# A change to a kernel

A Trainium2 kernel in raw Bass. Each change is traced through the code before it is run; then its result is given, and at the end why.

## The inputs

From the reference program:

~~~python
D_MODEL = 1024
BATCH = 1
SEQ = 256
DEPTH = 2
N_EVEN = (DEPTH + 1) // 2
N_ODD = DEPTH // 2
ROPE_THETA = 10000.0
NORM_EPS = 1e-6
MLA_HEADS = 8
MLA_Q_LORA = 384
MLA_KV_LORA = 256
MLA_NOPE = 64
MLA_ROPE = 32
MLA_V = 64
ATTN_Q_BLOCK = 128
MOBA_HEADS = 8
MOBA_HEAD_DIM = 64
MOBA_BLOCK = 256
MOBA_TOPK = 3
MOBA_Q_CHUNK = 32
MOBA_QKV = 3 * MOBA_HEADS * MOBA_HEAD_DIM
SPLIT_POINTS = (MLA_Q_LORA, MLA_Q_LORA + MLA_KV_LORA, MLA_Q_LORA + MLA_KV_LORA + MLA_ROPE)
D_IN_PROJ = MLA_Q_LORA + MLA_KV_LORA + MLA_ROPE + MOBA_QKV
D_MIX = MLA_HEADS * MLA_V + MOBA_HEADS * MOBA_HEAD_DIM
CONV_WIDTH = 31
PEER_HEADS = 8
PEER_N_KEYS = 128
PEER_N_EXPERTS = PEER_N_KEYS * PEER_N_KEYS
PEER_D_KEY = 256
PEER_D_HALF = PEER_D_KEY // 2
PEER_TOPK = 16
PEER_TOKEN_CHUNK = 128
kernel_name = "hybrid_mla_moba_conformer_peer"
~~~

The reference program's inputs, by name, type and shape:

~~~text
x: float32 [1, 256, 1024]
positions: int32 [1, 256]
norm_mix: float32 [2, 1024]
norm_ffn: float32 [2, 1024]
norm_final: float32 [1024]
attn_w_in: float32 [1, 1024, 2208]
mla_q_norm: float32 [1, 384]
mla_w_uq: float32 [1, 384, 768]
mla_kv_norm: float32 [1, 256]
mla_w_ukv: float32 [1, 256, 1024]
attn_w_out: float32 [1, 1024, 1024]
conv_w_in: float32 [1, 1024, 2048]
conv_b_in: float32 [1, 2048]
conv_w_dw: float32 [1, 31, 1024]
conv_b_dw: float32 [1, 1024]
conv_ln_g: float32 [1, 1024]
conv_ln_b: float32 [1, 1024]
conv_w_out: float32 [1, 1024, 1024]
conv_b_out: float32 [1, 1024]
peer_w_q: float32 [2, 1024, 2048]
peer_subkeys: float32 [2, 8, 2, 128, 128]
peer_u: float32 [2, 16384, 1024]
peer_v: float32 [2, 16384, 1024]
~~~

## The kernel

This version passes the check below. Parts that the changes do not touch are left out, as marked.

~~~python
from contextlib import ExitStack
import numpy as np
import concourse.bass as bass
from concourse import mybir
P = 128
SEQ, D = 256, 1024
TILES = SEQ // P
KD = D // P
LAYERS = 2
EPS = 1e-6
THETA = 10000.0
HEADS = 8
Q_LORA, KV_LORA, NOPE, ROPE, VD = 384, 256, 64, 32, 64
QK = NOPE + ROPE
HD = 64
MOBA = HEADS * HD
OFF_KV, OFF_ROPE = Q_LORA, Q_LORA + KV_LORA
OFF_MQ = OFF_ROPE + ROPE
OFF_MK, OFF_MV = OFF_MQ + MOBA, OFF_MQ + 2 * MOBA
D_IN = OFF_MQ + 3 * MOBA
NQ = HEADS * QK
TAPS = 31
KEYS, TOPK, HALF = 128, 16, 128
# ... lines 24 to 26 left out
CHUNK = 512
PROJ_CHUNKS = [(n, min(CHUNK, D_IN - n)) for n in range(0, D_IN, CHUNK)]
ATTN_HEADS = 2 * HEADS
QT = 32
QUAD = P // QT
GROUPS = P // QT
PER_GROUP = HEADS // QUAD
ROUNDS = GROUPS * PER_GROUP
# ... lines 35 to 37 left out
RING = 7
WTS = 4
DQ = D // QUAD
C_MIX = 0
C_BIN = C_MIX + LAYERS * KD
C_BDW = C_BIN + 2 * KD
C_LNG = C_BDW + KD
C_LNB = C_LNG + KD
C_QN = C_LNB + KD
C_KVN = C_QN + Q_LORA // P
C_TAPS = C_KVN + KV_LORA // P
COLS = C_TAPS + KD * TAPS
K_ID, K_IOTA = 0, P
# ... lines 51 to 57 stand in the diff
PAIRS = ATTN_HEADS // 2
J_OT2 = J_HEAD + 3 * PAIRS
J_W = J_OT2 + 2
N_MIX = J_W + 2
J_GLU, J_ACC, J_Z, J_CW = 2, 2 + KD, 4 + KD, 6 + KD
# ... lines 63 to 75 stand in the diff
NORM_AT.append(NORM_AT[PHASES - 1] + N_NORM)
# ... lines 77 to 83 stand in the diff
    return EARLY_Q + 1 + H + sum(H >= (t + 2) * HEADS for t in range(TILES))
def head_place(H):
    p, h = divmod(H, HEADS)
# ... lines 87 to 98 left out
def head_no(H):
    return HEAD_ORDER[H // HEADS][H % HEADS]
def head_at(H):
    return divmod(head_no(H) if H < HEADS else H % HEADS, QUAD)
def bank_no(j):
    if j >= PEER:
        return BANKS + (j - PEER) // 1000
    return j % BANKS if j < SECOND else BANKS + (j - SECOND) % BANKS
# ... lines 107 to 110 left out
HEAD_W = KD * 2 * HALF + 2 * KEYS
HEAD_A, HEAD_K = KD // 2 * 2 * HALF, KD * 2 * HALF
STAYED_K = 6
OUT_HEADS = [2, 4, 6, 8, 10, 12, 14]
# ... lines 115 to 138 left out
def build(nc, x_in, pos_in, cols_in, const_in, mask_in, w_in, w_uq, w_ukv, w_out, c_in, c_out, c_bout,
          heads_in, gains_in, table, out):
    f32, bf16, i32, u32 = mybir.dt.float32, mybir.dt.bfloat16, mybir.dt.int32, mybir.dt.uint32
    ALU, ACT, AX = mybir.AluOpType, mybir.ActivationFunctionType, mybir.AxisListType
    ctx = ExitStack()
    with ctx:
        def sb(name, words, dt=f32):
            return ctx.enter_context(nc.sbuf_tensor(name, [P, words], dt))
        def sem(name):
            return ctx.enter_context(nc.semaphore(name))
        ident = sb("ident", P)
        ident16 = sb("ident16", P, bf16)
        ident32 = sb("ident32", QT)
        rep = sb("rep", GROUPS * P)
        mask16 = sb("mask16", SEQ, bf16)
# ... lines 154 to 160 left out
        head = sb("head", HEAD_W)
        ring = sb("ring", RING * 2 * D + ROUNDS * 2 * KEYS)
        def xt(t):
            return x[:, t * D:(t + 1) * D]
        def row(b):
            return ring[:, b * 2 * D:(b + 1) * 2 * D]
        def scores_of(r, part_=slice(0, P)):
            return ring[part_, RING * 2 * D + r * 2 * KEYS:RING * 2 * D + (r + 1) * 2 * KEYS]
        xn = xns[:, 0:D]
        xnr = [xns[:, D:2 * D], xns[:, 2 * D:3 * D]]
        hT_ = hT[:, :].rearrange("p (k t) -> p k t", k=KD)
        xnT = hT_
        wq_, skT = head[:, 0:HEAD_K].rearrange("p (k n) -> p k n", k=KD), head[:, HEAD_K:HEAD_W]
        win_ = [ring[:, WIN_AT[n // w] * w * KD:(WIN_AT[n // w] + 1) * w * KD].rearrange("p (k n) -> p k n", k=KD) if w == CHUNK
                else xns[:, 0:w * KD].rearrange("p (k n) -> p k n", k=KD) for n, w in PROJ_CHUNKS]
        size = dict(uq=3 * NQ, ukv=2 * D, wout=KD * D, proj=TILES * D_IN, vmla=TILES * MOBA, qT=HEADS * P,
                    mqT=HEADS // 2 * P, kT=HEADS * SEQ, mkT=HEADS // 2 * SEQ, pp=4 * SEQ, o=D, sums=2 * ATTN_HEADS)
        conv_size = dict(cin=KD * 2 * D, cout=KD * CHUNK, uT=KD * (TAPS - 1 + SEQ), acc=D, v=D)
        arena = sb("arena", max(sum(size.values()), sum(conv_size.values())))
        at, part = 0, {}
# ... lines 181 to 189 left out
        wout = part["wout"].rearrange("p (k n) -> p k n", n=D)
        proj = [part["proj"][:, t * D_IN:(t + 1) * D_IN] for t in range(TILES)]
        vmla = [part["vmla"][:, t * MOBA:(t + 1) * MOBA] for t in range(TILES)]
        qT = part["qT"].rearrange("p (h t) -> p h t", h=HEADS)
        mqT = part["mqT"].rearrange("p (h t) -> p h t", h=HEADS // 2)
        kT = part["kT"].rearrange("p (h t) -> p h t", h=HEADS)
        mkT = part["mkT"].rearrange("p (h t) -> p h t", h=HEADS // 2)
        kfull = part["pp"][:, 0:NQ].rearrange("p (h d) -> p h d", h=HEADS)
        rtmp = [part[k][:, NQ:NQ + 256] for k in ("pp", "o")]
        pb = [part["pp"][:, i * SEQ:(i + 1) * SEQ] for i in range(2)]
        pT = [part["pp"][:, (2 + i) * SEQ:(3 + i) * SEQ].rearrange("p (k t) -> p k t", k=TILES) for i in range(2)]
        pb2 = part["pp"][:, 0:2 * SEQ]
        pT2 = part["pp"][:, 2 * SEQ:4 * SEQ]
        o = part["o"]
        qsb = o[:, 0:NQ]
        hT2_ = xnr[1].rearrange("p (k t) -> p k t", k=KD)
        hTs = [hT_, hT2_]
        cTs = [hT_, hT2_]
        cin = part["cin"].rearrange("p (j k n) -> p j k n", j=4, k=KD)
        kept = part["cin"][:, 0:(HEADS - 1) * HEAD_W]
        cout = part["cout"].rearrange("p (k n) -> p k n", k=KD)
        uT = part["uT"].rearrange("p (c t) -> p c t", c=KD)
        acc = part["acc"].rearrange("p (c t) -> p c t", c=KD)
        cbias = part["acc"]
        v = part["v"]
# ... lines 215 to 218 left out
        eq = sb("eq", 4 * P)
# ... lines 220 to 233 left out
        gident = sb("gident", TOPK * QT)
        dot = sb("dot", TOPK)
        gel = sb("gel", TOPK)
        wts = sb("wts", WTS * QT)
        small = sb("small", 16)
        smalli = sb("smalli", 2, i32)
        posi, posf = sel[:, 0:TILES].bitcast(i32), sel[:, TILES:2 * TILES]
# ... lines 241 to 267 stand in the diff
        spsum = ctx.enter_context(nc.psum_tensor("spsum", [P, CHUNK], f32))
        banks = [ctx.enter_context(nc.psum_tensor(f"bank{b}", [P, CHUNK], f32)) for b in range(BANKS)]
        banks += [qpsum, tpsum, spsum]
        def y_of(G, j):
            return ypsum[j * QT:(j + 1) * QT, G % 2 * CHUNK:G % 2 * CHUNK + DQ]
        ident_in, consts_in = sem("ident_in"), sem("consts_in")
        early_in = sem("early_in")
        first_in = [sem(f"first_in{H}") for H in range(HEADS)]
        x_loaded = [sem(f"x_loaded{t}") for t in range(TILES)]
        win_in = [sem(f"win_in{n}") for n in range(len(PROJ_CHUNKS))]
        uq_in, ukv_in, wout_in = sem("uq_in"), sem("ukv_in"), sem("wout_in")
        head_a_in, head_b_in, keys_in, kept_in = sem("head_a_in"), sem("head_b_in"), sem("keys_in"), sem("kept_in")
        gain_in = sem("gain_in")
        cin_in = [sem(f"cin_in{j}") for j in range(4)]
        cout_a_in, cout_b_in, cbias_in = sem("cout_a_in"), sem("cout_b_in"), sem("cbias_in")
        out_sent = sem("out_sent")
        bank_full = [sem(f"bank_full{b}") for b in range(2 * BANKS)]
        bank_free = [sem(f"bank_free{b}") for b in range(2 * BANKS)]
# ... lines 286 to 292 stand in the diff
        head_taken, cout_taken = sem("head_taken"), sem("cout_taken")
        routed = sem("routed")
        best_ready, exp_ready, gates_ready = sem("best_ready"), sem("exp_ready"), sem("gates_ready")
        dot_ready, wts_ready = sem("dot_ready"), sem("wts_ready")
        ring_free, settled = sem("ring_free"), sem("settled")
        row_in = [sem(f"row_in{b}") for b in range(RING)]
        y_taken, final_ready, id_ready = sem("y_taken"), sem("final_ready"), sem("id_ready")
        def full(eng, j):
            eng.wait_ge(bank_full[bank_no(j)], turn_no(j) + 1)
        def emptied(eng, j):
            eng.wait_ge(bank_free[bank_no(j)], turn_no(j) + 1)
# ... lines 304 to 307 left out
        def held(eng, signal, count):
            if count > 0:
                eng.wait_ge(signal, count)
        def settle(eng):
            eng.sem_inc(settled, 1)
        class Own:
            def __init__(self, eng, signal):
                self.eng, self.sem, self.n = eng, signal, 0
            def did(self, ins):
                ins.then_inc(self.sem, 1)
                self.n += 1
            def wait(self, back=0):
                self.eng.wait_ge(self.sem, self.n - back)
# ... lines 321 to 326 left out
        @block.sync
        def _(sp):
            sp.dma_start(ident[:, :], const_in[:, K_ID:K_ID + P]).then_inc(ident_in, 16)
# ... lines 330 to 337 stand in the diff
            sp.dma_start(part["wout"], w_out[:, :]).then_inc(wout_in, 16)
            def load_gain(p):
                n = min(p // TILES, LAYERS)
                if p == 0:
# ... lines 342 to 358 stand in the diff
            def load_piece(H, from_, to, signal):
                at_ = head_no(H) * HEAD_W
                sp.dma_start(head[:, from_:to], heads_in[H // (TILES * HEADS)][:, at_ + from_:at_ + to]).then_inc(signal, 16)
# ... lines 362 to 374 left out
            def load_conv_out(n):
                t, i = (0, n) if n < 2 else (1, 1)
                at_ = out_half(t, i) * CHUNK * KD
# ... lines 378 to 380 left out
                sp.dma_start(part["cout"][:, 0:m], c_out[:, at_:at_ + m]).then_inc(cout_a_in, 16)
                if n:
                    full(sp, CONV_AT[n - 1] + J_CW)
                sp.dma_start(part["cout"][:, m:2 * m], c_out[:, at_ + m:at_ + 2 * m]).then_inc(cout_b_in, 16)
            def load_conv_bias(t):
                full(sp, CONV_AT[t] + J_ACC)
                full(sp, CONV_AT[t] + J_ACC + 1)
# ... lines 388 to 427 stand in the diff
                full(sp, s_job(before))
                load_first_keys(H)
            for p in range(PHASES):
                if p == 2:
                    full(sp, CONV_AT[1] + J_GLU + KD - 1)
                    for h in range(HEADS - 1):
                        sp.dma_start(kept[:, h * HEAD_W:(h + 1) * HEAD_W],
                                     heads_in[1][:, h * HEAD_W:(h + 1) * HEAD_W]).then_inc(kept_in, 16)
                full(sp, rep_jobs(p * GROUPS + 3)[1])
                load_gain(p + 1)
                if p == 0:
                    n = KD * 2 * 256
                    sp.wait_ge(x_mixed, TILES)
                    for j in range(3):
                        sp.dma_start(part["cin"][:, j * n:(j + 1) * n], c_in[:, j * n:(j + 1) * n]).then_inc(cin_in[j], 16)
# ... lines 443 to 447 left out
                    sp.dma_start(part["cin"][:, 3 * n:4 * n], c_in[:, 3 * n:4 * n]).then_inc(cin_in[3], 16)
# ... lines 449 to 460 left out
        def _(pool):
            pool.sem_inc(ring_free, RING)
            for n in range(ALL_SLOTS):
                R, k = divmod(n, TOPK)
                b = n % RING
                if k == 0:
                    pool.wait_ge(routed, R + 1)
# ... lines 468 to 473 left out
                pool.indirect_dma_start(
                    out=row(b), out_offset=None, in_=table[:, :],
                    in_offset=bass.IndirectOffsetOnAxis(ap=idx[R % 2][:, k:k + 1], axis=0)).then_inc(row_in[b], 16)
        @block.tensor
        def _(pe):
            def mm(o_, l, r, start, stop, **kw):
                return nc.tensor.matmul(o_, l, r, start=start, stop=stop, **kw)
            def transposes(j, srcs, rows_=P):
                bank = bank_of(pe, j)
                for i, s in enumerate(srcs):
                    last = nc.tensor.transpose(bank[0:rows_, i * P:(i + 1) * P], s, ident[:, :])
                last.then_inc(bank_full[bank_no(j)], 1)
# ... lines 486 to 488 left out
            def gemm(j, lhs, rhs, width, half=None):
                bank = banks[bank_no(j)] if half == 1 else bank_of(pe, j)
# ... lines 491 to 493 left out
                if half != 0:
                    last.then_inc(bank_full[bank_no(j)], 1)
# ... lines 496 to 499 left out
            def project(t, c, ks=range(KD)):
                n, w = PROJ_CHUNKS[c]
                j = PROJ_JOB[t][c]
                if c == 0:
                    emptied(pe, PROJ_AT[t])
                    emptied(pe, PROJ_AT[t] + 1)
                if t == 0:
# ... lines 507 to 512 stand in the diff
            def turn_output(k):
# ... lines 514 to 533 stand in the diff
                J = MIX_AT[t]
                pe.wait_ge(cn_ready, t + 1)
                transposes(J + J_C, [proj[t][:, i * P:(i + 1) * P] for i in range(3)])
                transposes(J + J_C + 1, [proj[t][:, OFF_KV + i * P:OFF_KV + (i + 1) * P] for i in range(2)])
            def queries(t, i):
                w = (CHUNK, NQ - CHUNK)[i]
# ... lines 540 to 561 left out
            def scores(t, a):
                j, W = HEAD_AT[t] + 3 * a, (t + 1) * P
                if a == 0:
                    for i in range(MIX_AT[t] + J_QT, MIX_AT[t] + J_MQT):
                        emptied(pe, i)
                if a == HEADS:
# ... lines 568 to 583 stand in the diff
                emptied(pe, j + 1)
                vals = [vmla[s][:, a * VD:(a + 1) * VD] if a < HEADS else
                        proj[s][:, OFF_MV + (a - HEADS) * HD:OFF_MV + (a - HEADS + 1) * HD] for s in range(t + 1)]
                gemm(j + 2, [pT[a % 2][:, s, :] for s in range(t + 1)], vals, VD)
            def scores2(q):
# ... lines 589 to 592 left out
                bank = bank_of(pe, j)
# ... lines 594 to 601 left out
                last.then_inc(bank_full[bank_no(j)], 1)
# ... lines 603 to 606 left out
            def weigh_values2(q):
                j = HEAD_AT[1] + 3 * q
                emptied(pe, j + 1)
                bank = bank_of(pe, j + 2)
# ... lines 611 to 616 left out
                last.then_inc(bank_full[bank_no(j + 2)], 1)
# ... lines 618 to 627 left out
            def glu(t, i, g):
# ... lines 629 to 634 left out
                bank = bank_of(pe, j) if g == 0 else banks[bank_no(j)]
# ... lines 636 to 638 left out
                if g == 1:
                    last.then_inc(bank_full[bank_no(j)], 1)
            def tap(t, i):
                c, k = PE_TAPS[i]
                bank = banks[bank_no(TAPS_JOB[t])]
# ... lines 644 to 650 left out
                last.then_inc(tap_used if i < len(PE_TAPS) - 1 else bank_full[bank_no(TAPS_JOB[t])], 1)
            def conv_out(t, i, half):
# ... lines 653 to 655 left out
                pe.wait_ge(cout_b_in if half else cout_a_in, 16 * (t + i + 1))
                j, n = CONV_AT[t] + J_CW + i, out_half(t, i) * CHUNK
                bank = bank_of(pe, j) if half == 0 else banks[bank_no(j)]
# ... lines 659 to 662 left out
                else:
                    pe.wait_ge(cbias_in, 16 * (t + 1))
                    mm(bank[:, :], ones[0:1, :], cbias[0:1, n:n + CHUNK], False, True).then_inc(bank_full[bank_no(j)], 1)
# ... lines 666 to 722 left out
            def gains(p):
                pe.wait_ge(gain_in, 16 * (p + 1))
                for half in range(2):
                    j = NORM_AT[p] + half
                    bank = bank_of(pe, j)
                    mm(bank[:, :], ones[0:1, :], xn[0:1, half * CHUNK:(half + 1) * CHUNK], True, True).then_inc(bank_full[bank_no(j)], 1)
# ... lines 729 to 735 left out
            def replicate(G):
                for j, half in zip(rep_jobs(G), range(2)):
                    bank = bank_of(pe, j)
                    g = G % GROUPS
                    mm(bank[:, :], rep[:, g * P:(g + 1) * P], xn[:, half * CHUNK:(half + 1) * CHUNK], True, True)\
                        .then_inc(bank_full[bank_no(j)], 1)
            def early_heads():
                bank = bank_of(pe, EARLY_Q)
                pe.wait_ge(early_in, 16 * QUAD * (KD // 2 + 1))
# ... lines 745 to 751 stand in the diff
                transposes(EARLY_T, [q_t[:, c * HALF:(c + 1) * HALF] for c in range(2)])
                emptied(pe, EARLY_T)
                bank = bank_of(pe, EARLY_S)
                for c in range(2):
                    for s in range(QUAD):
                        last = mm(bank[s * QT:(s + 1) * QT, c * KEYS:(c + 1) * KEYS], q_T[:, c * P + s * QT:c * P + (s + 1) * QT],
                                  early_keys[s][:, c * KEYS:(c + 1) * KEYS], True, True, skip_group_check=True)
                last.then_inc(bank_full[bank_no(EARLY_S)], 1)
            def head_queries(H):
# ... lines 761 to 764 left out
                bank = bank_of(pe, q_job(H))
                if H < HEADS:
                    pe.wait_ge(first_in[H], 5 * 16)
# ... lines 768 to 771 left out
                for k in range(KD):
                    if streamed(H) and k == KD // 2 or H == PART_STAYED and k == STAYED_K:
                        pe.wait_ge(head_b_in, (H - STAYED) * 16)
                    at_ = (h - 1) * HEAD_W + k * 2 * HALF
# ... lines 776 to 786 left out
                last.then_inc(bank_full[bank_no(q_job(H))], 1)
# ... lines 788 to 790 left out
            def head_scores(H):
                p, h = divmod(H, HEADS)
                emptied(pe, t_job(H))
                bank = bank_of(pe, s_job(H))
                at_ = (h - 1) * HEAD_W + HEAD_K
# ... lines 796 to 800 left out
                last.then_inc(bank_full[bank_no(s_job(H))], 1)
# ... lines 802 to 828 left out
                    turn_input(p)
                for h in range(HEADS):
                    heads_at(p * HEADS + h, s - head_slot(p, h))
# ... lines 832 to 843 stand in the diff
                keys_values(0, i)
            turn_queries(0)
            turn_keys(0)
# ... lines 847 to 849 left out
            for a in range(ATTN_HEADS):
                turn_weights(0, a)
                if a + 1 < ATTN_HEADS:
                    scores(0, a + 1)
# ... lines 854 to 860 stand in the diff
            emptied(pe, NORM_AT[0] + 2)
            emptied(pe, NORM_AT[0] + 3)
            early_heads()
# ... lines 864 to 869 stand in the diff
            head_scores(0)
            head_turn(1)
# ... lines 872 to 890 left out
        def _(act):
            own = Own(act, act_step)
            def run(out_, in_, func=ACT.Copy, **kw):
                return nc.scalar.activation(out_, in_, func, **kw)
            def free(j, ins):
                ins.then_inc(bank_free[bank_no(j)], 1)
            def take(j, out_, n=CHUNK, rows_=P, **kw):
                full(act, j)
                free(j, run(out_, banks[bank_no(j)][0:rows_, 0:n], **kw))
# ... lines 900 to 907 left out
            def project(t, c):
                n, w = PROJ_CHUNKS[c]
                act.wait_ge(rnorm_ready, t + 1)
                take(PROJ_JOB[t][c], proj[t][:, n:n + w], w, scale=rnorm[:, t:t + 1])
# ... lines 912 to 938 left out
            def first_use(func):
                own.then(run(warm[:, :], ident[:, 0:1], func))
            def turn_moba(t):
                take(MOBA_AT[t], mqT[:, :, :].rearrange("p h t -> p (h t)"), scale=HD ** -0.5)
                turned_keys(MOBA_AT[t] + 1, mkT[:, :, t * P:(t + 1) * P], P)
            def exponentials(t, a):
                j, W = HEAD_AT[t] + 3 * a, (t + 1) * P
# ... lines 946 to 953 stand in the diff
                if q:
                    full(act, j - 2)
                for i in range(2):
                    last = run(pb2[:, i * SEQ:(i + 1) * SEQ], banks[bank_no(j)][:, i * SEQ:(i + 1) * SEQ], ACT.Exp,
                               bias=nmax[:, i:i + 1], accum_out=rows[:, 2 * q + i:2 * q + i + 1])
                free(j, last)
# ... lines 960 to 962 left out
            def glu(t, i):
# ... lines 964 to 967 left out
                own.then(run(sig[i % 2], banks[bank_no(j)][:, P:2 * P], ACT.Tanh, scale=0.5,
                             bias=cols[:, C_BIN + KD + c:C_BIN + KD + c + 1]))
                run(sig[i % 2], sig[i % 2], scale=0.5, bias=0.5).then_inc(sig_ready, 1)
            def tap_diagonal(t, i):
# ... lines 972 to 974 left out
                at_ = C_TAPS + c * TAPS + k
                run(diag[i % DIAGS], ident[:, :], scale=cols[:, at_:at_ + 1]).then_inc(tap_ready, 1)
            def take_taps(t):
                j = TAPS_JOB[t]
                full(act, j)
                for i in range(len(PE_TAPS) // TAPS):
                    c = PE_TAPS[i * TAPS][0]
                    last = run(acc[:, c, :], banks[bank_no(j)][:, i * P:(i + 1) * P], ACT.Identity,
                               bias=cols[:, C_BDW + c:C_BDW + c + 1])
                free(j, last)
            def silu(t, i):
                j = CONV_AT[t] + J_Z + i
                full(act, j)
                for k in range(4):
                    c = 4 * i + k
                    last = run(hT_[:, c, :], banks[bank_no(j)][:, k * P:(k + 1) * P], ACT.Silu,
                               scale=cols[:, C_LNG + c:C_LNG + c + 1], bias=cols[:, C_LNB + c:C_LNB + c + 1])
# ... lines 992 to 1062 left out
            def peer_exp(R):
                act.wait_ge(best_ready, R + 1)
                held(act, gates_ready, 2 * R)
                run(e_g[:, :], best[:, :], ACT.Exp, bias=nbest[:, 0:1], accum_out=e_sum[:, 0:1]).then_inc(exp_ready, 1)
            def weigh_slot(n):
                R, k = divmod(n, TOPK)
                act.wait_ge(dot_ready, n + 1)
                own.then(run(gel[:, k:k + 1], dot[:, k:k + 1], ACT.Gelu))
                if k == 0:
                    act.wait_ge(gates_ready, 2 * R + 1)
                if k == TOPK // 2:
                    act.wait_ge(gates_ready, 2 * R + 2)
                if n >= WTS:
                    act.wait_ge(ring_free, RING + n - WTS + 1)
                run(wts[:, n % WTS * QT:(n % WTS + 1) * QT], gident[:, k * QT:(k + 1) * QT], scale=gel[:, k:k + 1]).then_inc(wts_ready, 1)
            def take_group(G):
                g, t = G % GROUPS, G // GROUPS % TILES
                act.wait_ge(ring_free, RING + min((G + 1) * GROUP_SLOTS + 1, ALL_SLOTS))
# ... lines 1081 to 1098 left out
            for dst, src in ((posi[:, :], pos_in[:, :]), (inv[:, :], const_in[:, K_INV:K_INV + NF]), (eq[:, 0:SEQ], mask_in[:, :]),
                             (iota16[:, :], const_in[:, K_IOTA:K_IOTA + TOPK]), (ident32[:, :], const_in[:, K_ID32:K_ID32 + QT])):
                act.dma_start(dst, src).then_inc(consts_in, 16)
# ... lines 1102 to 1116 stand in the diff
                keys_values(0, i)
            turn_queries(0)
            for a in range(ATTN_HEADS):
# ... lines 1120 to 1122 left out
                if a == 2:
                    project(1, 4)
                if a - 1 in OUT_HEADS:
                    output_block(OUT_HEADS.index(a - 1))
            output_block(KD - 1)
            project(1, 2)
# ... lines 1129 to 1139 stand in the diff
            head_queries(1)
            head_scores(0)
            head_turn(1)
            for n in range(ALL_SLOTS):
                p, s = divmod(n, SLOTS)
                R, k = divmod(n, TOPK)
# ... lines 1146 to 1163 left out
        def _(dve):
            own = Own(dve, dve_step)
            V = nc.vector
            def free(j, ins):
                ins.then_inc(bank_free[bank_no(j)], 1)
# ... lines 1169 to 1186 left out
            def project(t):
                dve.wait_ge(x_loaded[t], 16)
                mean_square(xt(t), D, 0, o)
                power(small[:, 0:1], 1, small[:, 2:3], small[:, 4:5])
                V.tensor_copy(rnorm[:, t:t + 1], small[:, 2:3]).then_inc(rnorm_ready, 1)
            def rotate(src, heads, half, t, f0):
                c = trig[:, t * 2 * NF + f0:t * 2 * NF + f0 + half].unsqueeze(1).to_broadcast([P, heads, half])
                s = trig[:, t * 2 * NF + NF + f0:t * 2 * NF + NF + f0 + half].unsqueeze(1).to_broadcast([P, heads, half])
                x1, x2 = src[:, :, 0:half], src[:, :, half:2 * half]
                a, b = (r[:, 0:heads * half].rearrange("p (h d) -> p h d", h=heads) for r in rtmp)
                own.did(V.tensor_tensor(a, x1, s, ALU.mult))
                own.then(V.tensor_tensor(b, x2, s, ALU.mult))
                own.did(V.tensor_tensor(x1, x1, c, ALU.mult))
                own.then(V.tensor_tensor(x2, x2, c, ALU.mult))
# ... lines 1201 to 1207 stand in the diff
                power(small[:, 0:2], 2, small[:, 2:4], small[:, 4:6])
                V.tensor_scalar(proj[t][:, 0:Q_LORA], proj[t][:, 0:Q_LORA], small[:, 2:3], None, ALU.mult)
                V.tensor_scalar(proj[t][:, OFF_KV:OFF_ROPE], proj[t][:, OFF_KV:OFF_ROPE], small[:, 3:4], None, ALU.mult)\
                 .then_inc(cn_ready, 1)
            def rotate_key(t):
                dve.wait_ge(id_ready, 3)
                if t == 0:
                    emptied(dve, PROJ_AT[1] + 1)
# ... lines 1216 to 1221 stand in the diff
            def rotate_queries(t):
                for i in range(2):
                    emptied(dve, MIX_AT[t] + J_U + i)
                rotate(qsb.rearrange("p (h d) -> p h d", h=HEADS)[:, :, NOPE:QK], HEADS, ROPE // 2, t, 0)
                dve.sem_inc(qpe_ready, 1)
            def turn_keys(t):
                for i in range(2):
                    j = MIX_AT[t] + J_KT + i
                    full(dve, j)
                    free(j, V.tensor_copy(kT[0:QK, 4 * i:4 * i + 4, t * P:(t + 1) * P],
                                          banks[bank_no(j)][0:QK, :].rearrange("p (h t) -> p h t", h=4)))
# ... lines 1233 to 1240 stand in the diff
                if a == 0:
                    emptied(dve, MIX_AT[t] + J_KT + 1)
                free(j, V.tensor_copy(pT[a % 2][:, 0:t + 1, :].rearrange("p s t -> p (s t)"), banks[bank_no(j)][:, 0:(t + 1) * P]))
# ... lines 1244 to 1248 left out
            def maximum2(q):
                j = HEAD_AT[1] + 3 * q
                full(dve, j)
                V.tensor_reduce(nmax, banks[bank_no(j)][:, :].rearrange("p (h t) -> p h t", h=2), AX.X, ALU.max, negate=True)\
                 .then_inc(max_ready, 1)
# ... lines 1254 to 1257 left out
            def normalise2(q):
# ... lines 1259 to 1265 left out
                if q == PAIRS - 1:
                    emptied(dve, j)
                    dve.sem_inc(o_ready, 1)
            def mix_out(t, i):
# ... lines 1270 to 1273 left out
                if i == 1:
                    emptied(dve, j - 1)
                    emptied(dve, j)
                    dve.sem_inc(x_mixed, 1)
# ... lines 1278 to 1300 left out
            def taps_done():
                own.wait()
                dve.sem_inc(acc_ready, 1)
# ... lines 1304 to 1313 left out
            def conv_out(t, i):
                j = CONV_AT[t] + J_CW + i
                full(dve, j)
                n = out_half(t, i) * CHUNK
                xs = xt(t)[:, n:n + CHUNK]
                free(j, V.tensor_tensor(xs, xs, banks[bank_no(j)][:, :], ALU.add))
                emptied(dve, j)
# ... lines 1321 to 1327 stand in the diff
                if part_ == 0:
                    if R == 0:
                        emptied(dve, EARLY_S)
                    else:
                        emptied(dve, s_job(p * HEADS + ((r + (p == 0)) % PER_GROUP + 1) * QUAD - 1))
# ... lines 1333 to 1377 left out
                if part_ == 5:
                    V.scalar_tensor_tensor(out=idx[R % 2][:, :], in0=sel[:, 0:TOPK], scalar=float(KEYS),
                                           in1=sel[:, TOPK:2 * TOPK], op0=ALU.mult, op1=ALU.add).then_inc(routed, 1)
            def gates(R, half):
                if half == 0:
                    dve.wait_ge(exp_ready, R + 1)
                    own.then(V.reciprocal(e_inv[:, :], e_sum[:, :]))
                m = TOPK // 2
                if R:
                    dve.wait_ge(wts_ready, (R - 1) * TOPK + (half + 1) * m)
# ... lines 1388 to 1392 left out
            def dots(n):
# ... lines 1394 to 1397 left out
                dve.wait_ge(row_in[b], 16 * (n // RING + 1))
                u = row(b)[:, 0:D]
                V.tensor_tensor_reduce(out=u, in0=xnr[G % 2], in1=u, scale=1.0, scalar=0.0,
                                       op0=ALU.mult, op1=ALU.add, accum_out=dot[:, k:k + 1]).then_inc(dot_ready, 1)
            def peer_start(p):
# ... lines 1403 to 1406 left out
                for half in range(2 if p else 0):
                    j, at_ = NORM_AT[p] + half, slice(half * CHUNK, (half + 1) * CHUNK)
# ... lines 1409 to 1449 left out
            def final(t):
                dve.wait_ge(y_taken, PHASES * GROUPS - (TILES - 1 - t) * GROUPS)
                r = rms(xt(t), D)
                for half in range(2):
                    j, xs = NORM_AT[PHASES] + half, xt(t)[:, half * CHUNK:(half + 1) * CHUNK]
                    full(dve, j)
# ... lines 1456 to 1467 stand in the diff
                                  ident[:, :].rearrange("p (g t) -> p g t", g=GROUPS).unsqueeze(2).to_broadcast([P, GROUPS, QUAD, QT])))
            own.then(V.tensor_copy(posf[:, :], posi[:, :]))
            C1 = 6.28125
# ... lines 1471 to 1474 left out
            for t in range(TILES):
# ... lines 1476 to 1478 left out
                for c, quarter in ((0, 0.25), (1, 0.0)):
                    s = slice(c * NF, (c + 1) * NF)
                    own.then(V.tensor_scalar(turns[:, s], ang[:, s], float(1 / (2 * np.pi)), quarter, ALU.mult, ALU.add))
                    own.then(V.tensor_scalar(turns[:, s], turns[:, s], magic, -magic, ALU.add, ALU.add))
                    for part_ in (C1, C2, C3):
                        own.then(V.scalar_tensor_tensor(out=ang[:, s], in0=turns[:, s], scalar=-part_, in1=ang[:, s], op0=ALU.mult, op1=ALU.add))
                    if c == 0:
# ... lines 1486 to 1491 stand in the diff
            rotate_moba(0, OFF_MK)
            rotate_queries(0)
            turn_keys(0)
# ... lines 1495 to 1500 left out
            dve.wait_ge(out_ready, 1)
            V.tensor_tensor(xt(0), xt(0), ypsum[:, :], ALU.add).then_inc(x_mixed, 1)
# ... lines 1503 to 1508 left out
            for n in range(ALL_SLOTS):
                p, s = divmod(n, SLOTS)
                R, k = divmod(n, TOPK)
# ... lines 1512 to 1528 left out
def kernel(**inputs):
# ... lines 1530 to 1532 left out
    def rows(w):
# ... lines 1534 to 1567 left out
~~~

## The check

Each version is built for the chip and then run in the instruction-level simulator with its race detector on. The run must end, and the outputs must be finite and agree with the reference within bounds. A version can fail by a data race, a semaphore race, a deadlock, NaN or inf, wrong values, a read of memory that it has not written, or a refusal by the build. The simulator fills memory that was never written with NaN and refuses most reads of bytes that still belong to an earlier tile.

## Change 1, to the kernel above

~~~diff
--- before.py
+++ after.py
@@ -51,7 +51,7 @@
 K_INV = K_IOTA + TOPK
 K_ID32 = K_INV + NF
 KCOLS = K_ID32 + QT
-N_PROJ, N_NORM = 2 + len(PROJ_CHUNKS), 4
+N_PROJ, N_NORM = 5, 4
 N_ROW = 2
 J_C, J_U, J_KV, J_QT, J_KT, J_MQT, J_MKT, J_HEAD = 0, 2, 4, 6, 8, 10, 11, 12
 J_OT = J_HEAD + 3 * ATTN_HEADS
@@ -63,13 +63,14 @@
 N_CONV = J_CW + 2
 SECOND = 3000
 PROJ_AT = [0, SECOND]
-OUT_AT = SECOND + 6
+OUT_AT = SECOND + 7
 N_MOBA = 2
-MIX_AT = [N_PROJ, N_PROJ + J_OT - N_MOBA + N_NORM - N_ROW + 2]
+MIX_AT = [N_PROJ, N_PROJ + J_OT - N_MOBA + N_NORM - N_ROW + 3]
 HEAD_AT = [MIX_AT[0] + J_HEAD - N_MOBA, MIX_AT[1] + J_HEAD]
-MOBA_AT = [SECOND + 3, MIX_AT[1] + J_MQT]
+MOBA_AT = [SECOND + 4, MIX_AT[1] + J_MQT]
 NORM_AT = [MIX_AT[0] + J_OT - N_MOBA - N_ROW, MIX_AT[1] + N_MIX]
-PROJ_JOB = [[2, 3, 4, 5, 6], [SECOND + 2, NORM_AT[0] + N_NORM, OUT_AT + KD, NORM_AT[0] + N_NORM + 1, SECOND + 5]]
+PROJ_JOB = [[2, 3, 4, SECOND + 2, SECOND + 3],
+            [NORM_AT[0] + N_NORM + 2, NORM_AT[0] + N_NORM, OUT_AT + KD, NORM_AT[0] + N_NORM + 1, SECOND + 6]]
 WIN_AT = [3, 1, 0, 2]
 CONV_AT = [NORM_AT[1] + N_NORM, NORM_AT[1] + 2 * N_NORM + N_CONV]
 NORM_AT += [CONV_AT[0] + N_CONV, CONV_AT[1] + N_CONV]
@@ -77,7 +78,7 @@
 BANKS = 3
 PEER = 6000
 Q_BANK, T_BANK, S_BANK = PEER, PEER + 1000, PEER + 2000
-Q_TURN0, T_TURN0, S_TURN0 = 5, 5, 5
+Q_TURN0, T_TURN0, S_TURN0 = 6, 5, 5
 EARLY_Q, EARLY_T, EARLY_S = Q_BANK + Q_TURN0, T_BANK + T_TURN0, S_BANK + S_TURN0
 TAPS_JOB = [EARLY_Q + 1 + t + (t + 2) * HEADS for t in range(TILES)]
 def q_job(H):
@@ -241,27 +242,32 @@
         rnorm = sb("rnorm", TILES)
         warm = sb("warm", 1)
         ones = sb("ones", P)
+        hidden, turned = gident[:, 2 * P:3 * P], [gident[:, 3 * P:4 * P], wts[:, :]]
         rows, rinv = part["sums"][:, 0:ATTN_HEADS], part["sums"][:, ATTN_HEADS:2 * ATTN_HEADS]
         nmax = small[:, 14:16]
         W2 = 2 * 2 * HALF
+        o_, pp_, left = part["o"], part["pp"], proj[0]
+        kT2 = [kT[:, 0:4, P:SEQ], kT[:, 4:8, P:SEQ]]
+        mkT2 = mkT[:, :, P:SEQ]
         early_q = [[head[:, i * W2:(i + 1) * W2] for i in range(KD // 2)],
-                   [xnr[0][:, 0:W2], xnr[0][:, W2:2 * W2], vmla[1][:, 0:W2], proj[1][:, CHUNK:2 * CHUNK]],
-                   [row(6)[:, i * W2:(i + 1) * W2] for i in range(KD // 2)],
-                   [ring[:, RING * 2 * D + i * W2:RING * 2 * D + (i + 1) * W2] for i in range(KD // 2)]]
-        o_, pp_, left = part["o"], part["pp"], proj[0]
+                   [xnr[0][:, 0:W2], xnr[0][:, W2:2 * W2], vmla[1][:, 0:W2], mkT2],
+                   [proj[1][:, i * W2:(i + 1) * W2] for i in range(KD // 2)],
+                   [kT2[0], kT2[1], left[:, 0:W2], left[:, W2:2 * W2]]]
+        early_keys = [head[:, HEAD_K:HEAD_W], gident[:, 0:2 * KEYS], left[:, 2 * W2:2 * W2 + 2 * KEYS],
+                      left[:, 2 * W2 + 2 * KEYS:3 * W2]]
+        early_scores = gident[:, 2 * KEYS:4 * KEYS]
         room_a = [left[:, 0:W2], left[:, W2:2 * W2], left[:, 2 * W2:3 * W2], o_[:, 0:W2]]
         room_b = [pp_[:, 0:W2], pp_[:, W2:2 * W2], part["qT"][:, 0:W2], part["qT"][:, W2:2 * W2]]
-        room_d = [kT[:, 0:4, P:SEQ], kT[:, 4:8, P:SEQ], mkT[:, :, P:SEQ], mqT]
+        room_c, room_d = early_q[0], [kT2[0], kT2[1], mkT2, mqT]
         keys_a, keys_b, keys_c = o_[:, W2:W2 + 2 * KEYS], o_[:, W2 + 2 * KEYS:W2 + 4 * KEYS], head[:, HEAD_K:HEAD_W]
-        first_q = [room_a, room_b, early_q[0], room_d, room_a, room_b, early_q[0], room_a]
-        first_keys = [keys_a, keys_b, keys_c, vmla[1][:, 0:2 * KEYS], keys_a, keys_b, keys_c, keys_a]
+        first_q = [room_b, room_a, room_c, room_d, room_b, room_a, room_c, room_a]
+        first_keys = [keys_b, keys_a, keys_c, vmla[1][:, 0:2 * KEYS], keys_b, keys_a, keys_c, keys_a]
+        def half_of(pair, k):
+            if len(pair.shape) == 3:
+                return pair[:, k % 2 * 2:(k % 2 + 1) * 2, :]
+            return pair[:, k % 2 * 2 * HALF:(k % 2 + 1) * 2 * HALF]
         def first_w(H, k):
-            piece = first_q[H][k // 2]
-            if H == 3:
-                return piece[:, k % 2 * 2:(k % 2 + 1) * 2, :].rearrange("p a b -> p (a b)") if k >= 6 else piece[:, k % 2 * 2:(k % 2 + 1) * 2, :]
-            return piece[:, k % 2 * 2 * HALF:(k % 2 + 1) * 2 * HALF]
-        early_keys = [head[:, HEAD_K:HEAD_W], gident[:, 0:2 * KEYS], proj[1][:, 3 * CHUNK:3 * CHUNK + 2 * KEYS],
-                      proj[1][:, 3 * CHUNK + 2 * KEYS:4 * CHUNK]]
+            return half_of(first_q[H][k // 2], k)
         ypsum = ctx.enter_context(nc.psum_tensor("ypsum", [P, D], f32))
         qpsum = ctx.enter_context(nc.psum_tensor("qpsum", [P, CHUNK], f32))
         tpsum = ctx.enter_context(nc.psum_tensor("tpsum", [P, CHUNK], f32))
@@ -286,7 +292,7 @@
         dve_step, act_step = sem("dve_step"), sem("act_step")
         rnorm_ready, hn_ready, xn_ready, ones_ready = sem("rnorm_ready"), sem("hn_ready"), sem("xn_ready"), sem("ones_ready")
         cn_ready, rope_ready, qpe_ready = sem("cn_ready"), sem("rope_ready"), sem("qpe_ready")
-        max_ready, out_ready = sem("max_ready"), sem("out_ready")
+        max_ready, weights_ready, out_ready = sem("max_ready"), sem("weights_ready"), sem("out_ready")
         o_ready, x_mixed = sem("o_ready"), sem("x_mixed")
         tap_ready, tap_used = sem("tap_ready"), sem("tap_used")
         sig_ready, acc_ready, z_ready = sem("sig_ready"), sem("acc_ready"), sem("z_ready")
@@ -330,8 +336,12 @@
             sp.dma_start(xt(0), x_in[0:P, :]).then_inc(x_loaded[0], 16)
             sp.dma_start(cols[:, :], cols_in[:, :]).then_inc(ident_in, 16)
             for c, (n, w) in enumerate(PROJ_CHUNKS):
-                sp.dma_start(win_[c].rearrange("p k n -> p (k n)"), w_in[:, n * KD:(n + w) * KD]).then_inc(win_in[c], 16)
-                if c == 0:
+                room = win_[c].rearrange("p k n -> p (k n)")
+                parts = 2 if c == 0 else 1
+                for i in range(parts):
+                    m = w * KD // parts
+                    sp.dma_start(room[:, i * m:(i + 1) * m], w_in[:, n * KD + i * m:n * KD + (i + 1) * m]).then_inc(win_in[c], 16)
+                if c == 1:
                     sp.dma_start(xt(1), x_in[P:SEQ, :]).then_inc(x_loaded[1], 16)
             sp.dma_start(part["uq"], w_uq[:, :]).then_inc(uq_in, 16)
             sp.dma_start(part["ukv"], w_ukv[:, :]).then_inc(ukv_in, 16)
@@ -342,17 +352,17 @@
                     sp.dma_start(xn, gains_in[n:n + 1, :].to_broadcast([P, D])).then_inc(gain_in, 16)
                 else:
                     sp.dma_start(xn[0:1, :], gains_in[n:n + 1, :]).then_inc(gain_in, 16)
+            def load_pair(room, h, i, signal):
+                piece = heads_in[0][:, h * HEAD_W + i * W2:h * HEAD_W + (i + 1) * W2]
+                if len(room.shape) == 3:
+                    piece = piece.rearrange("p (a b) -> p a b", a=4)
+                sp.dma_start(room, piece).then_inc(signal, 16)
             def load_early(s, i):
-                at_ = s * HEAD_W + i * W2
-                sp.dma_start(early_q[s][i], heads_in[0][:, at_:at_ + W2]).then_inc(early_in, 16)
+                load_pair(early_q[s][i], s, i, early_in)
             def load_early_keys(s):
                 sp.dma_start(early_keys[s], heads_in[0][:, s * HEAD_W + HEAD_K:(s + 1) * HEAD_W]).then_inc(early_in, 16)
             def load_first(H, i):
-                at_ = head_no(H) * HEAD_W + i * W2
-                piece = heads_in[0][:, at_:at_ + W2]
-                if H == 3:
-                    piece = piece.rearrange("p (a b) -> p a b", a=4)
-                sp.dma_start(first_q[H][i], piece).then_inc(first_in[H], 16)
+                load_pair(first_q[H][i], head_no(H), i, first_in[H])
             def load_first_keys(H):
                 h = head_no(H)
                 sp.dma_start(first_keys[H], heads_in[0][:, h * HEAD_W + HEAD_K:(h + 1) * HEAD_W]).then_inc(first_in[H], 16)
@@ -388,40 +398,45 @@
                 sp.dma_start(cbias[0:1, :], c_bout[0:1, :]).then_inc(cbias_in, 16)
             for i in range(KD // 2):
                 load_early(0, i)
-            for s in range(QUAD):
-                load_early_keys(s)
-            full(sp, PROJ_JOB[1][0])
-            for s in (2, 3):
-                for i in range(KD // 2):
-                    load_early(s, i)
-            for i in range(3):
-                load_first(3, i)
+            for i in range(2):
+                load_early_keys(i)
+            for i in range(KD // 2):
+                load_early(2, i)
+            for i in range(2):
+                load_early(3, i)
             full(sp, MOBA_AT[0] + 1)
-            for i in range(3):
-                load_first(0, i)
+            for i in range(2, 4):
+                load_early(3, i)
+            for i in range(2, 4):
+                load_early_keys(i)
             full(sp, PROJ_JOB[1][4])
             load_gain(0)
             for i in range(KD // 2):
                 load_early(1, i)
             full(sp, HEAD_AT[0] + 3 * (HEADS - 1))
             for i in range(2, 4):
-                load_first(1, i)
+                load_first(0, i)
             full(sp, HEAD_AT[0] + 3 * (ATTN_HEADS - 1))
             load_first(3, 3)
             full(sp, HEAD_AT[0] + 3 * (ATTN_HEADS - 1) + 2)
             for i in range(2):
-                load_first(1, i)
+                load_first(0, i)
             full(sp, OUT_AT + KD - 1)
-            load_first(0, 3)
+            load_first(1, 3)
             for H in range(2):
                 load_first_keys(H)
             full(sp, EARLY_Q)
+            for i in range(2):
+                load_first(1, i)
             for i in range(4):
                 load_first(2, i)
+            for i in range(3):
+                load_first(3, i)
             full(sp, EARLY_S)
+            load_first(1, 2)
             for H in (2, 3):
                 load_first_keys(H)
-            for before, H in ((0, 4), (1, 5), (2, 6), (4, 7)):
+            for before, H in ((0, 4), (1, 5), (2, 6), (5, 7)):
                 full(sp, q_job(before))
                 for i in range(4):
                     load_first(H, i)
@@ -507,6 +522,8 @@
                     pe.wait_ge(win_in[c], 16)
                 bank = bank_of(pe, j) if ks[0] == 0 else banks[bank_no(j)]
                 for k in ks:
+                    if t == 0 and c == 0 and k == KD // 2:
+                        pe.wait_ge(win_in[c], 2 * 16)
                     last = mm(bank[:, 0:w], hTs[t][:, k, :], win_[c][:, k, :], k == 0, k == KD - 1)
                 if ks[-1] == KD - 1:
                     last.then_inc(bank_full[bank_no(j)], 1)
@@ -514,20 +531,22 @@
                 emptied(pe, HEAD_AT[0] + 3 * (2 * k) + 2)
                 emptied(pe, HEAD_AT[0] + 3 * (2 * k + 1) + 2)
                 transposes(OUT_AT + k, [o[:, k * P:(k + 1) * P]])
-            def add_output(k):
-                emptied(pe, OUT_AT + k)
-                if k == 0:
+            def add_output(k, half):
+                if half == 0:
+                    emptied(pe, OUT_AT + k)
+                if k == 0 and half == 0:
                     pe.wait_ge(wout_in, 16)
-                for half in range(2):
-                    last = mm(ypsum[:, half * CHUNK:(half + 1) * CHUNK], hT_[:, k, :], wout[:, k, half * CHUNK:(half + 1) * CHUNK],
-                              k == 0, k == KD - 1)
-                if k == KD - 1:
+                last = mm(ypsum[:, half * CHUNK:(half + 1) * CHUNK], hT_[:, k, :], wout[:, k, half * CHUNK:(half + 1) * CHUNK],
+                          k == 0, k == KD - 1)
+                if k == KD - 1 and half == 1:
                     last.then_inc(out_ready, 1)
             def fill(a):
                 if a < 2:
                     project(1, 4, range(4 * a, 4 * a + 4))
                 if a - 1 in OUT_HEADS:
-                    add_output(OUT_HEADS.index(a - 1))
+                    add_output(OUT_HEADS.index(a - 1), 0)
+                if a - 2 in OUT_HEADS:
+                    add_output(OUT_HEADS.index(a - 2), 1)
                 if a in OUT_HEADS:
                     turn_output(OUT_HEADS.index(a))
             def latents(t):
@@ -568,16 +587,15 @@
                     emptied(pe, MOBA_AT[t])
                     emptied(pe, MOBA_AT[t] + 1)
                 bank = bank_of(pe, j)
-                mm(bank[:, 0:W], ident16[:, :], mask16[:, SEQ - W:SEQ], True, False)
                 if a < HEADS:
                     l, r = qT[0:QK, a, :], kT[0:QK, a, 0:W]
                 else:
                     b, s = (a - HEADS) // 2, HD * (a % 2)
                     l, r = mqT[s:s + HD, b, :], mkT[s:s + HD, b, 0:W]
-                mm(bank[:, 0:W], l, r, False, True).then_inc(bank_full[bank_no(j)], 1)
+                mm(bank[:, 0:W], l, r, True, True).then_inc(bank_full[bank_no(j)], 1)
             def turn_weights(t, a):
                 j = HEAD_AT[t] + 3 * a
-                emptied(pe, j)
+                pe.wait_ge(weights_ready, a + 1)
                 transposes(j + 1, [pb[a % 2][:, s * P:(s + 1) * P] for s in range(t + 1)])
             def weigh_values(t, a):
                 j = HEAD_AT[t] + 3 * a
@@ -745,7 +763,7 @@
                 for k in range(KD):
                     for s in range(QUAD):
                         last = mm(bank[s * QT:(s + 1) * QT, 0:2 * HALF], xnT[:, k, 0:QT],
-                                  early_q[s][k // 2][:, k % 2 * 2 * HALF:(k % 2 + 1) * 2 * HALF],
+                                  half_of(early_q[s][k // 2], k),
                                   k == 0, k == KD - 1, skip_group_check=True)
                 last.then_inc(bank_full[bank_no(EARLY_Q)], 1)
                 emptied(pe, EARLY_Q)
@@ -832,12 +850,13 @@
             pe.wait_ge(ident_in, 2 * 16)
             turn_rows(0)
             project(0, 0)
+            project(0, 1)
             turn_rows(1)
-            for c in range(1, len(PROJ_CHUNKS)):
-                project(0, c)
-            project(1, 0)
+            project(0, 2)
+            project(0, 3)
             pe.wait_ge(consts_in, 5 * 16)
             latents(0)
+            project(0, 4)
             for i in range(2):
                 queries(0, i)
             for i in range(2):
@@ -854,7 +873,9 @@
                 fill(a)
                 weigh_values(0, a)
             turn_output(KD - 1)
-            add_output(KD - 1)
+            add_output(KD - 2, 1)
+            for half in range(2):
+                add_output(KD - 1, half)
             project(1, 2)
             turn_input(0)
             pe.wait_ge(ones_ready, 1)
@@ -864,6 +885,7 @@
             replicate(0)
             project(1, 1)
             project(1, 3)
+            project(1, 0)
             head_queries(0)
             head_turn(0)
             head_queries(1)
@@ -946,8 +968,8 @@
                 act.wait_ge(max_ready, t * ATTN_HEADS + a + 1)
                 if a >= 2:
                     emptied(act, j - 5)
-                free(j, run(pb[a % 2][:, 0:W], banks[bank_no(j)][:, 0:W], ACT.Exp,
-                            bias=nmax[:, a % 2:a % 2 + 1], accum_out=rows[:, a:a + 1]))
+                run(pb[a % 2][:, 0:W], turned[a % 2], ACT.Exp, scale=-1.0,
+                    bias=nmax[:, a % 2:a % 2 + 1], accum_out=rows[:, a:a + 1]).then_inc(weights_ready, 1)
             def exponentials2(q):
                 j = HEAD_AT[1] + 3 * q
                 act.wait_ge(max_ready, ATTN_HEADS + q + 1)
@@ -1102,15 +1124,15 @@
             act.wait_ge(ident_in, 2 * 16)
             turn_rows(0)
             project(0, 0)
+            project(0, 1)
             turn_rows(1)
-            project(0, 1)
             act.wait_ge(id_ready, 2)
             run(trig[:, :], trig[:, :], ACT.Sin).then_inc(id_ready, 1)
             first_use(ACT.Exp)
-            for c in range(2, len(PROJ_CHUNKS)):
-                project(0, c)
-            project(1, 0)
+            project(0, 2)
+            project(0, 3)
             latents(0)
+            project(0, 4)
             for i in range(2):
                 queries(0, i)
             for i in range(2):
@@ -1129,11 +1151,12 @@
             turn_input(0)
             take(EARLY_Q, q_t, 2 * HALF)
             take(EARLY_T, q_T, 2 * P)
-            take(EARLY_S, scores_of(0), 2 * KEYS)
+            take(EARLY_S, early_scores, 2 * KEYS)
             replicate(0)
             project(1, 1)
             peer_exp(0)
             project(1, 3)
+            project(1, 0)
             first_use(ACT.Gelu)
             head_queries(0)
             head_turn(0)
@@ -1201,7 +1224,7 @@
                 own.did(V.tensor_tensor(x1, x1, b, ALU.subtract))
                 own.then(V.tensor_tensor(x2, x2, a, ALU.add))
             def latents(t):
-                for c in range(len(PROJ_CHUNKS)):
+                for c in range(2 if t == 0 else len(PROJ_CHUNKS)):
                     emptied(dve, PROJ_JOB[t][c])
                 mean_square(proj[t][:, 0:Q_LORA], Q_LORA, 0)
                 mean_square(proj[t][:, OFF_KV:OFF_ROPE], KV_LORA, 1)
@@ -1216,6 +1239,8 @@
                 rotate(proj[t][:, OFF_ROPE:OFF_MQ].unsqueeze(1), 1, ROPE // 2, t, 0)
                 own.did(V.tensor_copy(kfull[:, :, NOPE:QK], proj[t][:, OFF_ROPE:OFF_MQ].unsqueeze(1).to_broadcast([P, HEADS, ROPE])))
             def rotate_moba(t, off):
+                if t == 0:
+                    emptied(dve, PROJ_JOB[t][2 if off == OFF_MQ else 3])
                 rotate(proj[t][:, off:off + MOBA].rearrange("p (h d) -> p h d", h=HEADS), HEADS, HD // 2, t, ROPE // 2)
                 if off == OFF_MK:
                     dve.sem_inc(rope_ready, 1)
@@ -1233,8 +1258,10 @@
             def maximum(t, a):
                 j = HEAD_AT[t] + 3 * a
                 full(dve, j)
-                V.tensor_reduce(nmax[:, a % 2:a % 2 + 1], banks[bank_no(j)][:, 0:(t + 1) * P], AX.X, ALU.max, negate=True)\
-                 .then_inc(max_ready, 1)
+                free(j, V.tensor_tensor_reduce(out=turned[a % 2], in0=hidden, in1=banks[bank_no(j)][:, 0:P], scale=-1.0, scalar=3.0e38,
+                                               op0=ALU.add, op1=ALU.min, accum_out=nmax[:, a % 2:a % 2 + 1]))
+                emptied(dve, j)
+                dve.sem_inc(max_ready, 1)
             def turn_weights(t, a):
                 j = HEAD_AT[t] + 3 * a + 1
                 full(dve, j)
@@ -1321,7 +1348,7 @@
             def route(R, part_):
                 p, r = divmod(R, ROUNDS)
                 layer = p // TILES
-                sc = scores_of(r)
+                sc = scores_of(r) if R else early_scores
                 top_, topi_, topf_ = (z[:, :].rearrange("p (c k) -> p c k", c=2) for z in (top, topi, topf))
                 sc_, sc2_ = (z.rearrange("p (c k) -> p c k", c=2) for z in (sc, cand))
                 low = -3.0e38
@@ -1456,12 +1483,12 @@
                     V.scalar_tensor_tensor(out=xs, in0=xs, scalar=r, in1=banks[bank_no(j)][:, :], op0=ALU.mult, op1=ALU.mult)\
                      .then_inc(final_ready, 1)
             project(0)
-            project(1)
             V.memset(ones[:, :], 1.0).then_inc(ones_ready, 1)
             dve.wait_ge(ident_in, 2 * 16)
             own.did(V.tensor_scalar(cols[:, C_BIN + KD:C_BIN + 2 * KD], cols[:, C_BIN + KD:C_BIN + 2 * KD], 0.5, None, ALU.mult))
             dve.wait_ge(consts_in, 5 * 16)
             own.did(V.tensor_copy(mask16[:, :], eq[:, 0:SEQ]))
+            own.did(V.tensor_copy(hidden, eq[:, P:SEQ]))
             own.wait()
             V.tensor_copy(ident16[:, :], ident[:, :]).then_inc(id_ready, 1)
             own.did(V.tensor_copy(rep[:, :].rearrange("p (g s t) -> p g s t", g=GROUPS, s=QUAD),
@@ -1486,6 +1513,7 @@
                         own.then(V.tensor_scalar(ang[:, s], ang[:, s], float(np.pi / 2), None, ALU.add))
                 own.then(V.tensor_scalar(trig[:, t * 2 * NF:(t + 1) * 2 * NF], ang, 3.1415925, -3.1415925, ALU.min, ALU.max))
             dve.sem_inc(id_ready, 1)
+            project(1)
             latents(0)
             rotate_key(0)
             rotate_moba(0, OFF_MQ)
~~~

### Trace

1. The diff in order.
 - Job constants: `N_PROJ` 7→5, `OUT_AT`, `MIX_AT[1]`, `MOBA_AT`, `PROJ_JOB`, `Q_TURN0` 5→6.
 - SBUF views: `hidden`, `turned`, `early_q`, `early_keys`, `early_scores`, `first_q`, `half_of`.
 - New semaphore `weights_ready`.
 - SP: window chunk 0 arrives in two DMAs on `win_in[0]`; `xt(1)` is issued later; early and first loads are reordered.
 - PE: `project` waits twice on `win_in[0]`; `add_output` is halved; t=0 scores drop the mask matmul; projection order changes.
 - ACT: `exponentials` reads `turned`; EARLY_S goes to `early_scores`; projection order changes.
 - DVE: `latents`, `rotate_moba`, `maximum` and `route` change; `project(1)` moves later.

2. Job counts. PE first set: rows 0 and 1, chunks 2, 3, 4, then `MIX_AT[0]` = 5. `HEAD_AT[0]` = 5+12-2 = 15. `NORM_AT[0]` = 5+60-2-2 = 61, of which 63 and 64 are used. The t=1 chunks take 65, 66, 67. `MIX_AT[1]` = 5+60-2+4-2+3 = 68. No gap appears.
 Second set: rows 0, 1; chunks (0,3), (0,4) at 2, 3; MOBA 4, 5; (1,4) at 6; OUT 7..14; (1,2) at 15. That is 16 jobs over three banks, in turns 6, 5, 5, which matches `Q_TURN0, T_TURN0, S_TURN0 = 6, 5, 5`. Banks 3..5 are `qpsum, tpsum, spsum`, so the PEER jobs continue there. The numbering closes.

3. The window load. The SP loop for c=0 has `parts = 2`, m = 512*8/2 = 2048 words, and both trips end in `.then_inc(win_in[c], 16)`. SP issues trip 0 and trip 1 back to back with no wait between them. PE for t=0, c=0 first executes `pe.wait_ge(win_in[c], 16)`, runs k=0..3 on the first half, and at k = KD//2 = 4 executes `pe.wait_ge(win_in[c], 2 * 16)`.
 Question: can the first wait be met by increments of the second DMA? The Trainium skill (DMA: Bandwidth & Descriptors) states that a DMA's 16 is a count of up to 16 engines finishing independently, that two DMAs in flight sharing one semaphore let an earlier threshold pass with the later DMA's increments, and that one semaphore is needed per in-flight slot.
 Numbers: with 128 partitions k=16, so trip 0 may have given 12 and trip 1 may have given 4, a sum of 16, while four engines of trip 0 have not landed. PE would then read stale words of `win_[0][:, 0..3, :]`.

4. Test of step 3 for something that orders the two. There is no SP wait between the trips, and both rise on the same semaphore. Being on one queue gives no completion order, by the same page. The wait at 32 is safe, because both are then complete, but it comes after the reads at k=0..3. Other split loads in the kernel use separate names: `cin_in[j]`, `head_a_in` / `head_b_in`, `cout_a_in` / `cout_b_in`. The printed sums on one semaphore are waited at their total: `ident_in` at 2*16, `consts_in` at 5*16, `first_in[H]` at 5*16, `early_in` at 16*4*5. So `win_in[0]` has an intermediate threshold that either of two unordered increments can meet. This stands as a semaphore race, at the first projection, on every schedule.

5. Chunk 0 stays in ring words 12288..16383 (`WIN_AT[0]` = 3) until project(1,0), which is now late. That covers row(6) and the score area. EARLY_S moved to `gident`. `scores_of(r)`, r≥1, is filled after PE head jobs issued behind project(1,0), and TensorE matmuls complete in program order, so those writes follow. The pool's gather into row(6) depends on waits in lines 468 to 473, which are left out; nothing is concluded there.

6. `early_q[2]` is `proj[1][:, i * W2:(i + 1) * W2]`, W2 = 512. Trip i=2 names columns 1024..1535. ACT's `project(1, 2)` runs `take(PROJ_JOB[t][c], proj[t][:, n:n + w], ...)` with n=1024, w=512, and stands before `take(EARLY_Q, ...)`.
 Is it ordered against the load? `load_early(2, 2)` is issued before `full(sp, MOBA_AT[0] + 1)`. The only printed wait on `early_in` is PE's in `early_heads`, which follows project(1,2) on PE. So the DMA write and the ACT write to those bytes are unordered. Further, EARLY_Q (q bank turn 6) needs the bank released by project(1,2) (turn 5), so head 2's weights for k=4,5 would be overwritten by projected columns or would themselves destroy them. This is a second fault, a data race and wrong values, much later in the run.

7. New maximum. `hidden` is copied from `eq[:, P:SEQ]` before `own.wait()`, and precedes its uses on DVE. `turned[0]` is gident 384..511 and `turned[1]` is `wts`, 4*32 = 128 words. One tensor input is in PSUM and one in SBUF, so the PSUM input limit holds. With scale -1 and min, `nmax` is minus the maximum, and ACT's `scale=-1.0` restores the sign. DVE waits for its own `free` increment before `sem_inc(max_ready, 1)`, so the increment follows completion.
 Reuse of `turned[a % 2]` at a+2: PE issues scores(a+2) after `turn_weights(0, a+1)`, whose wait `weights_ready` ≥ a+2 covers exponentials a. That closes.

8. Rooms. `kT2` and `mkT2` are columns P..SEQ, not used by t=0. `left` columns 0..1023 and 1024..1535 are loaded after `full(sp, MOBA_AT[0] + 1)`, when PE has already read the latent and key transposes, and MOBA values start at column 1696. `early_scores` overlaps `hidden` and `turned[0]`, but EARLY_S follows all t=0 heads. `half_of` gives [P,2,128] slices of the 3-D pieces, 256 columns, legal as a moving operand. (5,7): heads 5 and 7 both use `room_a`, and the load waits for q_job(5).

9. `latents` now waits for chunks 0 and 1, which cover columns 0..1023, past OFF_MQ = 672. `rotate_moba` waits for chunk 2 (to 1535) for queries and chunk 3 (to 2047) for keys, which reach column 1695. Both waits cover the reads. No cyclic wait shows: SP's removed `full(sp, PROJ_JOB[1][0])` gated only areas that are no longer used.

10. Weighing. Two faults stand. The partial wait on `win_in[0]` comes first, at the first projection, and needs no particular timing to be unsafe. The overlap at proj[1] columns 1024..1535 comes after sixteen heads. The forecast is a semaphore race on `win_in[0]`, with the data race of step 6 as second choice.

Verdict before the run: it fails with a semaphore race (chance of passing: 3 in 100).

### Result

The version failed with a semaphore race.

~~~text
SemaphoreRace: PE (I-2886) waits for semaphore $113 win_in0 >= 16, which can be met by SP (I-55) (incremented it to 16) and also by SP (I-56) (incremented it to 32): on hardware the wait may pass after either.
~~~

## Trying a fix

Steps 3 and 4 found this: PE's wait on $113 win_in0 >= 16 can be met by SP I-55 or I-56, the two halves of chunk 0. Each half needs its own semaphore. Step 6's overlap at `proj[1]` columns 1024..1535 also needs another room and a later load.

~~~diff
--- before.py
+++ after.py
@@ -252,5 +252,5 @@
         early_q = [[head[:, i * W2:(i + 1) * W2] for i in range(KD // 2)],
                    [xnr[0][:, 0:W2], xnr[0][:, W2:2 * W2], vmla[1][:, 0:W2], mkT2],
-                   [proj[1][:, i * W2:(i + 1) * W2] for i in range(KD // 2)],
+                   [row(0)[:, 0:W2] if i == 2 else proj[1][:, i * W2:(i + 1) * W2] for i in range(KD // 2)],
                    [kT2[0], kT2[1], left[:, 0:W2], left[:, W2:2 * W2]]]
         early_keys = [head[:, HEAD_K:HEAD_W], gident[:, 0:2 * KEYS], left[:, 2 * W2:2 * W2 + 2 * KEYS],
@@ -281,5 +281,5 @@
         first_in = [sem(f"first_in{H}") for H in range(HEADS)]
         x_loaded = [sem(f"x_loaded{t}") for t in range(TILES)]
-        win_in = [sem(f"win_in{n}") for n in range(len(PROJ_CHUNKS))]
+        win_in = [sem(f"win_in{n}") for n in range(len(PROJ_CHUNKS) + 1)]
         uq_in, ukv_in, wout_in = sem("uq_in"), sem("ukv_in"), sem("wout_in")
         head_a_in, head_b_in, keys_in, kept_in = sem("head_a_in"), sem("head_b_in"), sem("keys_in"), sem("kept_in")
@@ -341,5 +341,6 @@
                 for i in range(parts):
                     m = w * KD // parts
-                    sp.dma_start(room[:, i * m:(i + 1) * m], w_in[:, n * KD + i * m:n * KD + (i + 1) * m]).then_inc(win_in[c], 16)
+                    sp.dma_start(room[:, i * m:(i + 1) * m], w_in[:, n * KD + i * m:n * KD + (i + 1) * m])\
+                      .then_inc(win_in[len(PROJ_CHUNKS) if i else c], 16)
                 if c == 1:
                     sp.dma_start(xt(1), x_in[P:SEQ, :]).then_inc(x_loaded[1], 16)
@@ -401,5 +402,5 @@
             for i in range(2):
                 load_early_keys(i)
-            for i in range(KD // 2):
+            for i in (0, 1, 3):
                 load_early(2, i)
             for i in range(2):
@@ -426,4 +427,6 @@
             for H in range(2):
                 load_first_keys(H)
+            full(sp, PROJ_JOB[1][2])
+            load_early(2, 2)
             full(sp, EARLY_Q)
             for i in range(2):
@@ -524,5 +527,5 @@
                 for k in ks:
                     if t == 0 and c == 0 and k == KD // 2:
-                        pe.wait_ge(win_in[c], 2 * 16)
+                        pe.wait_ge(win_in[len(PROJ_CHUNKS)], 16)
                     last = mm(bank[:, 0:w], hTs[t][:, k, :], win_[c][:, k, :], k == 0, k == KD - 1)
                 if ks[-1] == KD - 1:
~~~

Each half of chunk 0 now has one 16 on its own semaphore, so neither wait can be met by the other DMA. Piece 2 of head 2 enters row(0) only after PE has finished with window 2, and `early_in` still totals 320. One semaphore is added. The main risk is the pool's gather into row(6), whose left-out waits may not cover the later project(1, 0). Chance of passing: 58 in 100.

The patched version failed with a data race.

~~~text
RaceCondition: Single-core race (core 0)
WRITE(hT) without proper synchronization with prior op READ(hT) which is PE instruction #54, but this WRITE is only synchronized with PE instructions through #51.
Prior Instruction I-2945 :  PE Matmult wait:S[bank_free3]>=1 out=[dt.float32@qpsum_set:[[512, 128], [1, 160]]] in=[dt.float32@xns_set:[[3072, 128], [1, 160]], dt.float32@hT_set:[[1024, 128], [1, 128]]] start_tensor_calc=True stop_tensor_calc=False tile_size=(128, 128) tile_position=(0, 0) 
Current Instruction I-7732 : ACT Activation wait:S[bank_full2]>=2 out=[dt.float32@hT_set:[[1024, 128], [1, 128]]] in=[dt.float32@bank2_set:[[512, 128], [1, 128]], 0, dt.float32@cols_set+56:[[309, 128], [1, 1]], 0] func=ActivationFunctionType.Copy 
~~~

### A second try, on top of the first

The first fault is gone; the new message is another one it hid. PE #54 (I-2945), 160 columns wide, is `project(0, 4)` reading `hT`. ACT I-7732 writes `hT`: bank2 at count 2 is job 5, `MIX_AT[0] + J_C`, so it is likely ACT's `latents(0)`, storing into `cTs[0]`, which is `hT_`. The change put `project(0, 4)` behind `latents(0)` on PE, so job 5's increment precedes those reads and cannot cover them. Every reader of the layer input must come before the latent transposes. Moving the projection ahead on PE and ACT supplies that and keeps each bank set's order, (0,3) then (0,4). The same hazard, a rewrite before a projection has read, threatens chunk 0's window: `project(1, 0)` now runs late, and the gather into row(6) needs a wait for it.

~~~diff
--- before.py
+++ after.py
@@ -482,4 +482,6 @@
                 R, k = divmod(n, TOPK)
                 b = n % RING
+                if n == RING - 1:
+                    full(pool, PROJ_JOB[1][0])
                 if k == 0:
                     pool.wait_ge(routed, R + 1)
@@ -858,7 +860,7 @@
             project(0, 2)
             project(0, 3)
+            project(0, 4)
             pe.wait_ge(consts_in, 5 * 16)
             latents(0)
-            project(0, 4)
             for i in range(2):
                 queries(0, i)
@@ -1135,6 +1137,6 @@
             project(0, 2)
             project(0, 3)
+            project(0, 4)
             latents(0)
-            project(0, 4)
             for i in range(2):
                 queries(0, i)
~~~

Job 5 now follows all reads of `hT` by `project(0, 4)` on PE, so ACT's wait for bank2 orders the overwrite. ACT takes the jobs in PE's order, and no bank turn changes. The pool's added wait depends on PE work that needs nothing from the pool, so it closes no cycle. The remaining risk is another overlap later in the run, in the moved early and first rooms. Chance of passing: 66 in 100.

The patched version passed the check.

The run confirms both reported faults cured together; the patched version was not run on a chip. No run tested the move of piece 2 to `row(0)` alone, nor the pool's wait alone. "needs a wait for it" guesses at left-out lines of the pool, so that wait may add more order than needed. "Every reader of the layer input must come before the latent transposes" is stricter than the rule: tile 1's projections read `hTs[1]`, and for tile 0 ACT could instead have waited for the count of `project(0, 4)` before it wrote `hT`. Given up are the early load of piece 2, now behind `project(1, 2)`, and the placing of `project(0, 4)` behind `latents(0)`.

## Why change 1 failed

The message states the rule. The Trainium skill (DMA: Bandwidth & Descriptors) gives the cause: completion counts engines that finish independently. Before the change, chunk 0 came in one DMA with one wait.

The second fault's rule: a count orders only the reads issued before its increment. Before the change, PE projected all five chunks of tile 0 ahead of `latents(0)`, so the transposes' count covered the reads of `hT`. ACT's lines that write `hT` there are left out; the message's `cols_set+56` is column `C_QN`, which fits `latents(0)`.

A chip would be exposed to the first fault too: the page reports stale partitions on trn2 from this pattern. This kernel on a chip: not run.

The trace in hindsight. The forecast was right, for the right cause: step 3 found it and step 4 excluded an ordering.

Step 4, "The printed sums on one semaphore are waited at their total", is false as a general claim: `gain_in` is waited at `16 * (p + 1)` and `cout_a_in` at `16 * (t + i + 1)`.

Step 9, "gated only areas that are no longer used", is false: the removed wait also stood before `load_first(3, i)` into kT and mkT halves, which early heads now use.

The trace missed the race on `hT`. Step 2 counted the jobs and step 9 checked the waits of `latents` and `rotate_moba`, but neither asked what `project(0, 4)` still reads after `latents(0)`.

Step 6's second fault, columns 1024..1535 of `proj[1]`, was not reported by any run. The patched version lacks it, since that piece now goes to `row(0)`. Step 5 left the pool's gather open on left-out lines. The patched version adds a wait there, and the runs do not settle whether it was needed.

To carry over. When one load is split into two DMAs so that work can start on the first half, check that a wait below the combined total cannot be met by the other half's increments. If it can, give each transfer its own semaphore or order the second after the first has completed. When a reader is moved later, check that nothing overwrites its operand on a count raised before it.
